# A change to a kernel

A Trainium2 kernel in raw Bass. Each change is traced through the code before it is run; then its result is given, and at the end why.

## The inputs

From the reference program:

~~~python
D_MODEL = 1024
BATCH = 1
SEQ = 512
DEPTH = 2
N_A_LAYERS = DEPTH // 2
N_B_LAYERS = DEPTH - N_A_LAYERS
CONV_KERNEL = 31
HEAD_DIM = 64
N_HEADS = D_MODEL // HEAD_DIM
DILATED_GROUPS = ((128, 1), (512, 4), (2048, 16))
N_DGROUPS = len(DILATED_GROUPS)
GROUP_WIDTH = N_HEADS * HEAD_DIM
BLOCK = 128
ROPE_THETA = 10000.0
N_EXPERT_GROUPS = 4
EXPERTS_PER_GROUP = 4
N_EXPERTS = N_EXPERT_GROUPS * EXPERTS_PER_GROUP
TOP_K_INNER = 2
D_EXPERT = D_MODEL // 2
EPS = 1e-6
kernel_name = "yoco_conformer_dilated_attn_hmoe"
_drawn_inputs = setup_inputs
def setup_inputs(seed: int = 0) -> dict:
    key = jax.random.key(seed)
    ks = jax.random.split(key, 24)
    f32 = jnp.float32
    D = D_MODEL
    def nrm(k, shape, fan_in):
        return jax.random.normal(k, shape, f32) * (fan_in ** -0.5)
    def gain(k, shape):
        return 1.0 + 0.05 * jax.random.normal(k, shape, f32)
    def bias(k, shape):
        return 0.02 * jax.random.normal(k, shape, f32)
    return {
        "x": jax.random.normal(ks[0], (BATCH, SEQ, D), f32),
        "a_norm": gain(ks[1], (N_A_LAYERS, D)),
        "a_w_in": nrm(ks[2], (N_A_LAYERS, D, 2 * D), D),
        "a_b_in": bias(ks[3], (N_A_LAYERS, 2 * D)),
        "a_w_dw": nrm(ks[4], (N_A_LAYERS, CONV_KERNEL, D), CONV_KERNEL),
        "a_b_dw": bias(ks[5], (N_A_LAYERS, D)),
        "a_ln_g": gain(ks[6], (N_A_LAYERS, D)),
        "a_ln_b": bias(ks[7], (N_A_LAYERS, D)),
        "a_w_out": nrm(ks[8], (N_A_LAYERS, D, D), D),
        "a_b_out": bias(ks[9], (N_A_LAYERS, D)),
        "kv_norm": gain(ks[10], (D,)),
        "w_kv": nrm(ks[11], (D, 2 * N_DGROUPS * GROUP_WIDTH), D),
        "b_norm": gain(ks[12], (N_B_LAYERS, D)),
        "b_w_q": nrm(ks[13], (N_B_LAYERS, D, N_DGROUPS * GROUP_WIDTH), D),
        "b_w_o": nrm(ks[14], (N_B_LAYERS, GROUP_WIDTH, D), GROUP_WIDTH),
        "ffn_norm": gain(ks[15], (DEPTH, D)),
        "router_group": nrm(ks[16], (DEPTH, D, N_EXPERT_GROUPS), D),
        "router_expert": nrm(ks[17], (DEPTH, N_EXPERT_GROUPS, D, EXPERTS_PER_GROUP), D),
        "w_gate": nrm(ks[18], (DEPTH, N_EXPERTS, D, D_EXPERT), D),
        "w_up": nrm(ks[19], (DEPTH, N_EXPERTS, D, D_EXPERT), D),
        "w_down": nrm(ks[20], (DEPTH, N_EXPERTS, D_EXPERT, D), D_EXPERT),
        "final_norm": gain(ks[21], (D,)),
    }
def setup_inputs(seed=0):
    import zlib
    import numpy as np
    out = dict(_drawn_inputs(seed))
    spreads = {}
    factors = {'kv_norm': 3.571, 'b_norm': 8.0}
    for name, (base, spread) in spreads.items():
        noise = np.random.default_rng([zlib.crc32(name.encode()), seed]).standard_normal(out[name].shape)
        drawn = base * np.exp(spread * noise) if base else spread * noise
        out[name] = __import__('jax').numpy.asarray(drawn.astype(out[name].dtype))
    for name, factor in factors.items():
        out[name] = (out[name] * factor).astype(out[name].dtype)
    return out
~~~

## The kernel

This version passes the check below. Parts that the changes do not touch are left out, as marked.

~~~python
from contextlib import ExitStack
import concourse.bass as bass
from concourse import mybir
ALU = mybir.AluOpType
ACT = mybir.ActivationFunctionType
AX = mybir.AxisListType.X
F32 = mybir.dt.float32
F32R = mybir.dt.float32r
BF16 = mybir.dt.bfloat16
U16 = mybir.dt.uint16
U32 = mybir.dt.uint32
I32 = mybir.dt.int32
P = 128
D = 1024
T = 512
NT = T // P
KT = D // P
CONV = 31
PAD = CONV - 1
HEAD = 64
NP_HEADS = D // HEAD // 2
NG = 3
E = 16
EG = 4
F = 512
FT = F // P
EPS = 1e-6
MAXC = T // P
XB = 8
# ... lines 30 to 38 left out
BY_BANDS = (1, 3, 5, 6, 7)
KV_ORDER = ([(1, 0), (0, 0), (1, 1), (1, 2), (0, 1)] + [(1, kt) for kt in range(3, KT)]
            + [(0, kt) for kt in range(2, KT)])
V_NORM = {"a": 0, "kv": 8, "q": 16, "f0": 24, "f1": 32}
NORM_COLS = 40
ROW_BANKS = ((5, 6), (7, 1))
# ... lines 45 to 49 left out
        self.eng, self.sem, self.n, self.base = eng, sem, 0, 0
# ... lines 51 to 53 left out
    def wait(self, back=0):
        self.eng.wait_ge(self.sem, self.base + self.n - back)
# ... lines 56 to 59 left out
        self.base = i * per + 0
# ... lines 61 to 63 left out
        self.base = 0
        self.n = self.saved + self.per * trips
class Count:
    def __init__(self, sem, keys, per):
        self.sem = sem
        self.before = {k: sum(per[:i]) for i, k in enumerate(keys)}
    def at(self, key, n):
        return self.before[key] + n
class Later:
# ... lines 73 to 79 stand in the diff
    y_dram = [nc.dram_tensor(f"y_dram{l}", (2 * T, D), F32).ap() for l in range(2)]
    u_dram = nc.dram_tensor("u_dram", (KT, P, T), F32).ap()
    c_dram = nc.dram_tensor("c_dram", (KT, P, T), F32).ap()
    x_dram = nc.dram_tensor("x_dram", (T, D), F32).ap()
    with ExitStack() as ctx:
# ... lines 85 to 88 left out
        base = (nc.sbuf_base + 63) // 64 * 64
        def at(name, kib, shape, dt=F32):
            return nc.alloc_sbuf_tensor_at(name, shape, dt, offset=base + int(kib * 1024))
# ... lines 92 to 94 left out
        WR = at("WR", 48, [P, 6 * 4096])
        WO = at("WO", 144, [P, KT, D])
        SC = at("SC", 176, [P, 7680])
        ident = at("ident_sb", 206, [P, P])
# ... lines 99 to 106 left out
        wgh, wuh = at("wgh", 16, [P, KT, F], F32R), at("wuh", 144, [P, KT, F], F32R)
        wgl = [at(f"wgl{b}", 48 + 16 * b, [P, KT, F], F32R) for b in range(2)]
        wul = [at(f"wul{b}", 80 + 16 * b, [P, KT, F], F32R) for b in range(2)]
        xgh = [at(f"xgh{b}", 160 + 4 * b, [P, KT, P], F32R) for b in range(2)]
        xgl = [at(f"xgl{b}", 168 + 4 * b, [P, KT, P], F32R) for b in range(2)]
# ... lines 112 to 131 left out
        PS = [ctx.enter_context(nc.psum_tensor(f"PS{b}", [P, 512], F32)) for b in range(8)]
# ... lines 133 to 183 left out
        wg = [cut(WR, b * 4096, KT, F) for b in range(2)]
        wu = [cut(WR, (2 + b) * 4096, KT, F) for b in range(2)]
        wd = [cut(WR, (4 + b) * 4096, FT, D) for b in range(2)]
        xg = [cut(SC, b * D, D) for b in range(2)]
        gain_row = cut(SC, 6144, D)
        sil = cut(SC, 4096, F)
        hid = cut(SC, 4608, F)
        hidT = cut(SC, 5120, FT, P)
        yst = [cut(SC, 5632 + b * D, D) for b in range(2)]
# ... lines 193 to 198 stand in the diff
            nonlocal o
            n = 1
            for d in dims:
                n *= d
            ap = cut(HTQf, o, *dims)
            o += n
            return ap.bitcast(dt) if dt != F32 else ap
# ... lines 206 to 230 left out
        rk = rs(2 * NT)
        ge = rs(2 * NT, MAXC + 1)
# ... lines 233 to 246 stand in the diff
        two_i = rs(2, dt=I32)
        parity = rs(4)
        slot_ids = rs(SLOTS, dt=U32)
# ... lines 250 to 259 left out
        spread_w = [rs(T) for _ in range(2)]
# ... lines 261 to 295 left out
        half = KT // 2
# ... lines 297 to 310 left out
        x_upd = Count(sem("x_upd"), norms, [0, 0, NT, 0, NT])
        v_steps, p_steps = sem("v_steps"), sem("p_steps")
        win_in = [sem(f"win_in{b}") for b in range(2)]
        u_mm, sig_done, glu_done, conv_mm, yph_done = (sem(s) for s in ("u_mm", "sig_done", "glu_done", "conv_mm", "yph_done"))
        lead_done = Count(sem("lead_done"), ("w_in", "w_out"), [KT, KT])
        wil_done, taps_done = sem("wil_done"), sem("taps_done")
# ... lines 317 to 319 left out
        bout_added, mean_mm, ln_d, ln_sq, var_mm = (sem(s) for s in ("bout_added", "mean_mm", "ln_d", "ln_sq", "var_mm"))
        ln_n, silu_done, wout_mm = (sem(s) for s in ("ln_n", "silu_done", "wout_mm"))
        silu_lead, silu_trail = sem("silu_lead"), sem("silu_trail")
# ... lines 323 to 341 left out
        wg_in = [[sem(f"wg_in{l}{b}") for b in range(2)] for l in L2]
        wu_in = [[sem(f"wu_in{l}{b}") for b in range(2)] for l in L2]
        wd_in = [[sem(f"wd_in{l}{b}") for b in range(2)] for l in L2]
        gate_mm = [sem(f"gate_mm{l}") for l in L2]
        up_mm = [sem(f"up_mm{l}") for l in L2]
        hT_mm = [sem(f"hT_mm{l}") for l in L2]
        down_mm = [sem(f"down_mm{l}") for l in L2]
        sil_done = [sem(f"sil_done{l}") for l in L2]
        hid_done = [sem(f"hid_done{l}") for l in L2]
        hidT_done = [sem(f"hidT_done{l}") for l in L2]
        y_done = [sem(f"y_done{l}") for l in L2]
        gh_done, gl_done, uh_done, ul_done, xh_done, xl_done, y_free = (
            [sem(f"{name}{l}") for l in L2] for name in ("gh_done", "gl_done", "uh_done", "ul_done", "xh_done", "xl_done", "y_free"))
        y_stored = [[sem(f"y_stored{l}{b}") for b in range(2)] for l in L2]
# ... lines 356 to 359 left out
        rope_ab_done, hi_done, oTh_done, oTl_done, x_spilled = (sem(s) for s in ("rope_ab_done", "hi_done", "oTh_done", "oTl_done", "x_spilled"))
        rope_done, v_done = (sem(s) for s in ("rope_done", "v_done"))
        s1_mm, max_done, row_mm, vT_done, v_mm = (sem(s) for s in ("s1_mm", "max_done", "row_mm", "vT_done", "v_mm"))
        s2_mm, exp_done, pv_mm, oT_done, wo_mm = (sem(s) for s in ("s2_mm", "exp_done", "pv_mm", "oT_done", "wo_mm"))
        fin_in, y_ready, out_stored = sem("fin_in"), sem("y_ready"), sem("out_stored")
        sum_mm = [Later(u_mm, KT), Later(conv_mm, len(BY_BANDS))]
# ... lines 366 to 371 stand in the diff
        def turned(ap):
            return ap.rearrange("p (s t) -> p s t", s=PH)
        HALVES = (slice(0, TP // 2), slice(TP // 2, TP))
        block = ctx.enter_context(nc.Block())
        @block.sync
        def _(sp):
            for n in range(NT):
                sp.dma_start(X[:, n, :], x[0, n * P:(n + 1) * P, :]).then_inc(x_in[n], 16)
            for b in range(2):
                sp.dma_start(w_in_sb[b].rearrange("p a b c -> p (a b c)"), a["w_in"][b]).then_inc(win_in[b], 16)
            def expert_load(l, j, b, dst, name, s):
                src = a[name][bass.ds(j, 1), :, :].rearrange("e p n -> (e p) n") if not isinstance(j, int) else a[name][j]
                sp.dma_start(dst[b].rearrange("p a b -> p (a b)"), src).then_inc(s[l][b], 16)
# ... lines 385 to 433 left out
            def moe_sp(l):
# ... lines 435 to 454 left out
                if l == 1:
                    expert_load(1, E + 1, 1, wd, "w_down", wd_in)
                sp.wait_ge(routed.sem, routed.at(l, 1))
# ... lines 458 to 474 stand in the diff
                for b in range(2):
                    sp.wait_ge(y_stored[l][b], last * 16)
                sp.wait_ge(y_cleared.sem, y_cleared.at(32 * (l + 1)))
                for n in range(NT):
                    if n == 2:
                        sp.wait_ge(gate_mm[l], 2 * last + two + 1)
# ... lines 481 to 484 left out
            sp.wait_ge(up_mm[0], 2 * last_0 + 1)
# ... lines 486 to 490 left out
                sp.wait_ge(x_upd.sem, x_upd.at("kv", n + 1))
                sp.dma_start(x_dram[n * P:(n + 1) * P, :], X[:, n, :]).then_inc(x_spilled, 16)
            sp.dma_start(rope_t[:, :, :], a["rope"]).then_inc(att_const, 16)
            sp.wait_ge(xT_ready.sem, xT_ready.at("kv", KT))
# ... lines 495 to 522 left out
        def _(pool):
# ... lines 524 to 541 left out
            def moe_pool(l):
# ... lines 543 to 554 left out
                for b in range(2):
                    nc.gpsimd.memset(xg[b], 0.0).then_inc(iota_done.sem, 1)
                nc.gpsimd.memset(zeros, 0.0).then_inc(iota_done.sem, 1)
                pool.wait_ge(iota_done.sem, iota_done.at(l, 5))
                def gather(b, n):
                    if not isinstance(n, int) or n > 0:
                        nc.gpsimd.tensor_copy(scol[b], src_ids[:, bass.ds(2 * n + b, 1)]).then_inc(scol_done[l], 1)
                        pool.wait_ge(xgT_mm[l][b], n)
                        pool.wait_ge(scol_done[l], 2 * n + (b - 1))
                    if b > 0 or not isinstance(n, int) or n > 0:
                        nc.gpsimd.tensor_tensor(idle[:, :], ident[:, 0:1], ident[:, 0:1], ALU.mult)
# ... lines 566 to 571 stand in the diff
                    nc.gpsimd.tensor_tensor(idle[:, :], ident[:, 0:1], ident[:, 0:1], ALU.mult)
                    pool.indirect_dma_start(y_dram[l], bass.IndirectOffsetOnAxis(ap=dcol[b], axis=0), yst[b], None,
                                            bounds_check=2 * T - 1, oob_is_err=False).then_inc(y_stored[l][b], 16)
# ... lines 575 to 578 left out
                last = pool.value_load(last_i[0:1, 0:1], min_val=E // 2 - 1, max_val=(E + XB) // 2 - 1)
                before = pool.value_load(last_i[0:1, 1:2], min_val=E // 2 - 2, max_val=(E + XB) // 2 - 2)
                def clear(b):
                    nc.gpsimd.tensor_copy(zcol[b], slot_ids[:, bass.ds(2 * last + b, 1)]).then_inc(p_steps, 1)
                    steps.n += 1
                    steps.wait()
                    nc.gpsimd.tensor_tensor(idle[:, :], ident[:, 0:1], ident[:, 0:1], ALU.mult)
                    pool.indirect_dma_start(y_dram[l], bass.IndirectOffsetOnAxis(ap=zcol[b], axis=0), zeros, None,
                                            bounds_check=2 * T - 1, oob_is_err=False).then_inc(y_cleared.sem, 16)
                def stored(n):
                    for b in range(2):
# ... lines 590 to 607 stand in the diff
                pair(before, False)
                stored(last)
            moe_pool(0)
            pool.wait_ge(xn_ready.sem, xn_ready.at("kv", NT))
# ... lines 612 to 618 left out
            def turning_sums(i):
                for t in range(6):
                    dst, g = (Qh, t) if t < 3 else (Kh, t - 3)
# ... lines 622 to 636 left out
        def _(act):
# ... lines 638 to 757 left out
            def moe_act(l):
                rows_norm_act(l)
# ... lines 760 to 837 stand in the diff
                if used is not None:
                    act.wait_ge(unit_mm, used)
                nc.scalar.activation(wh[:, s, :], wraw[:, s, :], ACT.Copy).then_inc(wh_done, 1)
# ... lines 841 to 898 left out
        def _(dve):
# ... lines 900 to 939 left out
                dve.wait_ge(lead_done.sem, lead_done.at("w_in", c + 1))
# ... lines 941 to 1087 left out
            def add_stored(n, l):
                dve.wait_ge(x_in[n], 48 * (l + 1))
                steps.step(V.scalar_tensor_tensor(X[:, n, :], yq[n][0], wt[0][:, n, :], X[:, n, :], ALU.mult, ALU.add))
                V.scalar_tensor_tensor(X[:, n, :], yq[n][1], wt[1][:, n, :], X[:, n, :], ALU.mult, ALU.add).then_inc(y_added.sem, 1)
            def add_sum(n, h):
                cols = slice(h * 512, (h + 1) * 512)
                return V.tensor_tensor(X[:, n, cols], X[:, n, cols], PS[SUM_BANKS[(2 * n + h) % 4]][:, :], ALU.add)
# ... lines 1095 to 1101 left out
                dve.wait_ge(x_upd.sem, x_upd.at(("kv", "out")[l], n + 1))
# ... lines 1103 to 1225 left out
            def moe_dve(l):
                routing(l)
                def trail(raw, hi, lo, lead_done, done, m, qs=range(2)):
                    for q in qs:
                        kts = slice(q * KT // 2, (q + 1) * KT // 2)
                        dve.wait_ge(lead_done, 2 * m + (q + 1))
# ... lines 1232 to 1243 stand in the diff
                mixing_weights(l)
# ... lines 1245 to 1252 stand in the diff
                        return ap.rearrange("p (n o) -> p n o", o=1).to_broadcast([P, NT, P])
                    to = spread_w[b].rearrange("p (n r) -> p n r", n=NT)
                    steps.step(V.scalar_tensor_tensor(mix[b], col, last2[:, b:b + 1], wt_all, ALU.is_equal, ALU.mult))
                    steps.mark(V.tensor_tensor(to, rk_hot[:, 0:NT, :], over_rows(mix[b][:, 0:NT]), ALU.mult))
                    steps.step(V.tensor_tensor(part, rk_hot[:, NT:, :], over_rows(mix[b][:, NT:]), ALU.mult))
                    if b == 0:
# ... lines 1259 to 1307 stand in the diff
            rows_norm_dve(0, wout_mm)
            two_0 = moe_dve(0)
            def trailing(s, m):
                dve.wait_ge(wh_done, m)
                V.tensor_tensor(wl[:, s, :], wraw[:, s, :], wh[:, s, :].bitcast(F32), ALU.subtract).then_inc(wl_done, 1)
# ... lines 1313 to 1315 left out
            def pair_dve(i):
                for t in range(6):
                    tab = 2 if t < 3 else 0
                    src = PS[t % 2]
# ... lines 1320 to 1387 left out
        def _(pe):
# ... lines 1389 to 1555 left out
            def moe_pe(l):
# ... lines 1557 to 1568 left out
                keep_busy(l, "rows")
# ... lines 1570 to 1582 stand in the diff
                            pe.wait_ge(ready, 2 * m + (kt // (KT // 2) + 1))
                        M.matmul(dst, xgh[b][:, kt, :], hi[:, kt, :], start=kt == 0, stop=False)
# ... lines 1585 to 1668 stand in the diff
                pe.wait_ge(ht_dve.sem, ht_dve.at("kv", KV_ORDER.index((q, kt)) + 1))
            def pair_pe(i):
# ... lines 1671 to 1674 left out
                for t in range(6):
                    hi, lo, g = (HQh, HQl, t) if t < 3 else (HTh, HTl, t - 3)
                    if t == 3:
                        pe.wait_ge(ht_act.sem, ht_act.at("kv", 2 * KT))
                        pe.wait_ge(ht_dve.sem, ht_dve.at("kv", 2 * KT))
# ... lines 1680 to 1815 left out
    ident = np.eye(P, dtype=np.float32)
# ... lines 1817 to 1856 left out
    kv = f["w_kv"].reshape(P, KT, 2, NG, NP_HEADS, P)
# ... lines 1858 to 1877 left out
~~~

## The check

Each version is built for the chip and then run in the instruction-level simulator with its race detector on. The run must end, and the outputs must be finite and agree with the reference within bounds. A version can fail by a data race, a semaphore race, a deadlock, NaN or inf, wrong values, a read of memory that it has not written, or a refusal by the build. The simulator fills memory that was never written with NaN and refuses most reads of bytes that still belong to an earlier tile.

## Change 1, to the kernel above

~~~diff
--- before.py
+++ after.py
@@ -73,7 +73,7 @@
     def __init__(self, sem, base):
         self.sem, self.base = sem, base
     def at(self, n):
-        return self.base + n
+        return n + self.base
 def build_program(nc, a):
     x, out = a["x"], a["out"]
     xn_dram = [nc.dram_tensor(f"xn_dram{l}", (T, D), F32).ap() for l in range(2)]
@@ -193,6 +193,9 @@
         rt = cut(SC, 7680 - KT * (EG + E), KT, EG + E)
         yq = [[cut((SC, HTf)[n // 2], (2 * (n % 2) + k) * D, D) for k in range(2)] for n in range(NT)]
         zeros = cut(SC, 2 * D, D)
+        wdh = at("wdh", 184, [P, FT, 512], F32R)
+        wdl = [at(f"wdl{b}", 112 + 16 * b, [P, FT, D], F32R) for b in range(2)]
+        hTh = at("hTh", 196, [P, FT, P], F32R)
         SUM_BANKS = (5, 7, 0, 1)
         o = 0
         def rs(*dims, dt=F32):
@@ -233,14 +236,15 @@
         inblk = rs(2 * NT, MAXC)
         col4 = rs(2 * NT, MAXC)
         col = rs(2 * NT)
+        hTl = at("hTl", 32 + o / 256, [P, FT, P], F32R)
         hr = rs(2 * NT, E)
         big = rs16(2 * NT * MAXC * E).rearrange("p (a b c) -> p a b c", a=2 * NT, b=MAXC)
+        match = rs(XB, MAXC - 1, E)
         over = rs(MAXC - 1, E)
         pos = cs(MAXC * E // 2).bitcast(BF16).rearrange("p (a b) -> p a b", a=MAXC)
         nover = rs(1)
         gadd = rs(2 * NT)
         half4 = rs(4)
-        match = rs(XB, MAXC - 1, E)
         blk_e = rs(E + XB, dt=I32)
         blk_f = rs(XB)
         last_i = rs(2, dt=I32)
@@ -366,6 +370,10 @@
         sum_add = [Later(glu_done, KT), Later(ln_d, KT)]
         spread_set = Later(ln_n, KT + 1)
         spread_mm, spread_sb = Later(var_mm, KT), Later(sig_done, KT)
+        hTh_done = [Later(wil_done, KT), Later(v_done, 3 * NP_HEADS)]
+        dh_done = [Later(silu_trail, KT), Later(hi_done, 2 * NP_HEADS)]
+        dl_done = [Later(bout_added, NT), Later(oTl_done, KT)]
+        down_half = [Later(yph_done, len(BY_BANDS)), Later(vT_done, 3 * NP_HEADS)]
         y_added, y_cleared = Later(taps_done, len(BY_TAPS)), Later(sem("y_cleared"), 0)
         def in_phases(ap):
             return ap.rearrange("p (t s) -> p s t", s=PH)
@@ -458,17 +466,32 @@
                 last = sp.value_load(last_i[0:1, 0:1], min_val=E // 2 - 1, max_val=(E + XB) // 2 - 1)
                 two = sp.value_load(two_i[0:1, 0:1], min_val=0, max_val=1)
                 before = sp.value_load(last_i[0:1, 1:2], min_val=E // 2 - 2, max_val=(E + XB) // 2 - 2)
-                def expert_loads(i, bs, uses):
-                    for b in bs:
-                        j = sp.value_load(blk_e[0:1, bass.ds(2 * i + b, 1)], min_val=0, max_val=E - 1) + l * E
-                        for dst, name, s, used in ((wg, "w_gate", wg_in, gate_mm), (wu, "w_up", wu_in, up_mm), (wd, "w_down", wd_in, down_mm)):
-                            sp.wait_ge(used[l], uses + b)
-                            expert_load(l, j, b, dst, name, s)
-                with sp.Fori(1, last) as i:
-                    expert_loads(i, (0, 1), 2 * i - 1)
-                expert_loads(last, (0,), 2 * before + 1)
+                def expert_of(i, b):
+                    return sp.value_load(blk_e[0:1, bass.ds(2 * i + b, 1)], min_val=0, max_val=E - 1) + l * E
+                def gate_up_loads(i, b, uses):
+                    j = expert_of(i, b)
+                    sp.wait_ge(gate_mm[l], uses + b)
+                    expert_load(l, j, b, wg, "w_gate", wg_in)
+                    sp.wait_ge(up_mm[l], uses + b)
+                    expert_load(l, j, b, wu, "w_up", wu_in)
+                def down_load(i, b, uses):
+                    j = expert_of(i, b)
+                    sp.wait_ge(down_mm[l], uses + b)
+                    expert_load(l, j, b, wd, "w_down", wd_in)
+                gate_up_loads(1, 0, 1)
+                gate_up_loads(1, 1, 1)
+                down_load(1, 0, 1)
+                with sp.Fori(2, last) as i:
+                    gate_up_loads(i, 0, 2 * i - 1)
+                    down_load(i - 1, 1, 2 * i - 3)
+                    gate_up_loads(i, 1, 2 * i - 1)
+                    down_load(i, 0, 2 * i - 1)
+                gate_up_loads(last, 0, 2 * before + 1)
+                down_load(before, 1, 2 * before - 1)
+                down_load(last, 0, 2 * before + 1)
                 with sp.If(two > 0):
-                    expert_loads(last, (1,), 2 * before + 1)
+                    gate_up_loads(last, 1, 2 * before + 1)
+                    down_load(last, 1, 2 * before + 1)
                 if l == 1:
                     sp.wait_ge(gate_mm[1], 2 * last + two + 1)
                     sp.dma_start(fin_g, a["final_norm"].to_broadcast([P, D])).then_inc(fin_in, 16)
@@ -566,6 +589,8 @@
                     pool.indirect_dma_start(xg[b], None, xn_dram[l], bass.IndirectOffsetOnAxis(ap=scol[b], axis=0),
                                             bounds_check=T - 1, oob_is_err=False).then_inc(gathered[l][b], 16)
                 def scatter(b, n):
+                    if not isinstance(n, int):
+                        pool.wait_ge(y_stored[l][b], n * 16)
                     nc.gpsimd.tensor_copy(dcol[b], slot_ids[:, bass.ds(2 * n + b, 1)]).then_inc(dcol_done[l], 1)
                     pool.wait_ge(y_done[l], 2 * n + (b + 2))
                     pool.wait_ge(dcol_done[l], 2 * n + (b + 1))
@@ -590,18 +615,16 @@
                         pool.wait_ge(y_stored[l][b], n * 16)
                     nc.gpsimd.tensor_tensor(spare[:, 7:8], ident[:, 0:1], ident[:, 0:1], ALU.mult).then_inc(y_free[l], 1)
                 def pair(i, more):
-                    if not isinstance(i, int):
-                        stored(i)
                     for b in range(2):
                         if more:
                             pool.wait_ge(gathered[l][b], (i + 2) * 16)
                             gather(b, i + 2)
                         scatter(b, i)
                 for b in range(2):
+                    clear(b)
+                for b in range(2):
                     pool.wait_ge(gathered[l][b], 16)
                     gather(b, 1)
-                for b in range(2):
-                    clear(b)
                 pair(0, True)
                 with pool.Fori(1, before) as i:
                     pair(i, True)
@@ -760,78 +783,101 @@
                 act.wait_ge(gdiff.sem, gdiff.at(l, 1))
                 nc.scalar.activation(gexp, gexp, ACT.Exp).then_inc(gexp_done.sem, 1)
                 nc.scalar.activation(pick, pick, ACT.Exp).then_inc(gexp_done.sem, 1)
-                def lead(src, dst, w_in, done, n):
+                def lead(src, dst, w_in, done, n, qs=range(2)):
                     act.wait_ge(w_in, n * 16)
-                    for q in range(2):
+                    for q in qs:
                         kts = slice(q * KT // 2, (q + 1) * KT // 2)
                         nc.scalar.activation(dst[:, kts, :], src[:, kts, :], ACT.Copy).then_inc(done, 1)
-                def gate_lead(b, n, used):
+                def gate_lead(b, n, used, qs=range(2)):
                     if used is not None:
                         act.wait_ge(gate_mm[l], used)
-                    lead(wg[b], wgh, wg_in[l][b], gh_done[l], n)
+                    lead(wg[b], wgh, wg_in[l][b], gh_done[l], n, qs)
                 def up_lead(b, n, used):
                     if used is not None:
                         act.wait_ge(up_mm[l], used)
                     lead(wu[b], wuh, wu_in[l][b], uh_done[l], n)
-                def rows_lead(b, n):
+                def rows_lead(b, n, banks=0):
                     act.wait_ge(xgT_mm[l][b], n)
                     for q in range(2):
-                        nc.scalar.activation(xgh[b][:, 4 * q:4 * q + 4, :], PS[ROW_BANKS[b][q]][:, :].rearrange("p (a b) -> p a b", a=4),
+                        nc.scalar.activation(xgh[b][:, 4 * q:4 * q + 4, :], PS[ROW_BANKS[banks][q]][:, :].rearrange("p (a b) -> p a b", a=4),
                                              ACT.Copy).then_inc(xh_done[l], 1)
                 gate_lead(0, 1, None)
                 up_lead(0, 1, None)
                 for b in range(2):
-                    rows_lead(b, 1)
+                    rows_lead(b, 1, b)
                 act.wait_ge(routed.sem, routed.at(l, 1))
                 two = act.value_load(two_i[0:1, 0:1], min_val=0, max_val=1)
                 last = act.value_load(last_i[0:1, 0:1], min_val=E // 2 - 1, max_val=(E + XB) // 2 - 1)
-                def pair(i, more):
-                    def silu_gate(b):
-                        act.wait_ge(gate_mm[l], 2 * i + (b + 1))
-                        act.wait_ge(hid_done[l], 2 * i + (b + 1))
-                        nc.scalar.activation(sil, PS[0][:, :], ACT.Silu).then_inc(sil_done[l], 1)
+                before = act.value_load(last_i[0:1, 1:2], min_val=E // 2 - 2, max_val=(E + XB) // 2 - 2)
+                def silu_gate(i, c):
+                    act.wait_ge(gate_mm[l], 2 * i + (c + 1))
+                    act.wait_ge(hid_done[l], 2 * i + (c + 1))
+                    nc.scalar.activation(sil, PS[0][:, :], ACT.Silu).then_inc(sil_done[l], 1)
+                def down_lead(h, i, b):
+                    nc.scalar.activation(wdh[:, :, :], wd[b][:, :, h * 512:(h + 1) * 512], ACT.Copy).then_inc(dh_done[l].sem, 1)
+                def split_block(i, c):
+                    p, n = (c - 1) % 2, (c + 1) % 2
+                    act.wait_ge(hT_mm[l], 2 * i + c)
+                    nc.scalar.activation(hTh[:, :, :].rearrange("p a b -> p (a b)"), PS[2][:, :], ACT.Copy).then_inc(hTh_done[l].sem, 1)
+                    act.wait_ge(wd_in[l][p], (i + 1) * 16)
+                    if isinstance(i, int) and i == 0 and c == 1:
+                        act.wait_ge(y_cleared.sem, y_cleared.at(32 * (l + 1)))
+                    down_lead(0, i, p)
+                    silu_gate(i, c)
+                    gate_lead(n, i + 2, None, [0])
+                    act.wait_ge(down_half[l].sem, down_half[l].at(2 * i + c))
+                    down_lead(1, i, p)
+                    gate_lead(n, i + 2, None, [1])
+                    if not isinstance(i, int):
+                        act.wait_ge(y_stored[l][p], i * 16)
+                    nc.scalar.activation(yst[p][:, 0:512], PS[3][:, :], ACT.Copy)
+                    rows_lead(n, i + 2)
+                    up_lead(n, i + 2, 2 * i + (c + 1))
+                    act.wait_ge(down_mm[l], 2 * i + c)
+                    nc.scalar.activation(yst[p][:, 512:1024], PS[4][:, :], ACT.Copy).then_inc(y_done[l], 1)
+                silu_gate(0, 0)
+                gate_lead(1, 1, 1)
+                up_lead(1, 1, 1)
+                for c in (1, 2):
+                    split_block(0, c)
+                with act.Fori(1, before) as i:
+                    for c in (1, 2):
+                        split_block(i, c)
+                split_block(before, 1)
+                rows_lead(1, before + 2, 1)
+                act.wait_ge(down_mm[l], 2 * before + 2)
+                act.wait_ge(y_stored[l][1], before * 16)
+                nc.scalar.activation(yst[1][:, 0:512], PS[3][:, :], ACT.Copy)
+                nc.scalar.activation(yst[1][:, 512:1024], PS[4][:, :], ACT.Copy).then_inc(y_done[l], 1)
+                def last_pair(i):
                     def store_y(b):
-                        to = yst[b] if more else yst[0]
                         act.wait_ge(down_mm[l], 2 * i + (b + 1))
-                        act.wait_ge(y_free[l], i + 1)
-                        nc.scalar.activation(to[:, 0:512], PS[3][:, :], ACT.Copy)
-                        nc.scalar.activation(to[:, 512:1024], PS[4][:, :], ACT.Copy).then_inc(y_done[l], 1)
-                    silu_gate(0)
-                    if more:
+                        act.wait_ge(y_free[l], 2)
+                        nc.scalar.activation(yst[0][:, 0:512], PS[3][:, :], ACT.Copy)
+                        nc.scalar.activation(yst[0][:, 512:1024], PS[4][:, :], ACT.Copy).then_inc(y_done[l], 1)
+                    silu_gate(i, 0)
+                    def copy_hidT(b):
+                        act.wait_ge(hT_mm[l], 2 * i + (b + 1))
+                        if b == 1:
+                            act.wait_ge(down_mm[l], 2 * i + 1)
+                        nc.scalar.activation(hidT.rearrange("p a b -> p (a b)"), PS[2][:, :], ACT.Copy).then_inc(hidT_done[l], 1)
+                    with act.If(two > 0):
                         gate_lead(1, i + 1, 2 * i + 1)
                         up_lead(1, i + 1, 2 * i + 1)
-                        silu_gate(1)
-                        gate_lead(0, i + 2, 2 * i + 2)
-                        rows_lead(0, i + 2)
-                        up_lead(0, i + 2, 2 * i + 2)
-                        store_y(0)
-                        rows_lead(1, i + 2)
+                        silu_gate(i, 1)
+                    copy_hidT(0)
+                    act.wait_ge(spread_mm.sem, spread_mm.at(l + 1))
+                    nc.scalar.activation(spread_w[0], PS[5][:, :], ACT.Copy).then_inc(spread_sb.sem, 1)
+                    store_y(0)
+                    with act.If(two > 0):
+                        copy_hidT(1)
+                        act.wait_ge(y_done[l], 2 * i + 2)
+                        nc.scalar.activation(yst[1], yst[0], ACT.Copy)
+                        nc.scalar.activation(spread_w[1], PS[5][:, :], ACT.Copy).then_inc(hidT_done[l], 1)
+                        act.wait_ge(hidT_done[l], 2 * i + 3)
+                        nc.scalar.activation(spread_w[0], PS[6][:, :], ACT.Copy)
                         store_y(1)
-                    else:
-                        def copy_hidT(b):
-                            act.wait_ge(hT_mm[l], 2 * i + (b + 1))
-                            if b == 1:
-                                act.wait_ge(down_mm[l], 2 * i + 1)
-                            nc.scalar.activation(hidT.rearrange("p a b -> p (a b)"), PS[2][:, :], ACT.Copy).then_inc(hidT_done[l], 1)
-                        with act.If(two > 0):
-                            gate_lead(1, i + 1, 2 * i + 1)
-                            up_lead(1, i + 1, 2 * i + 1)
-                            silu_gate(1)
-                        copy_hidT(0)
-                        act.wait_ge(spread_mm.sem, spread_mm.at(l + 1))
-                        nc.scalar.activation(spread_w[0], PS[5][:, :], ACT.Copy).then_inc(spread_sb.sem, 1)
-                        store_y(0)
-                        with act.If(two > 0):
-                            copy_hidT(1)
-                            act.wait_ge(y_done[l], 2 * i + 2)
-                            nc.scalar.activation(yst[1], yst[0], ACT.Copy)
-                            nc.scalar.activation(spread_w[1], PS[5][:, :], ACT.Copy).then_inc(hidT_done[l], 1)
-                            act.wait_ge(hidT_done[l], 2 * i + 3)
-                            nc.scalar.activation(spread_w[0], PS[6][:, :], ACT.Copy)
-                            store_y(1)
-                with act.Fori(0, last) as i:
-                    pair(i, True)
-                pair(last, False)
+                last_pair(last)
             moe_act(0)
             def leading(s, n, m, used):
                 act.wait_ge(wu_raw[s], n)
@@ -1232,12 +1278,12 @@
                         V.tensor_tensor(lo[:, kts, :], raw[:, kts, :], hi[:, kts, :].bitcast(F32), ALU.subtract).then_inc(done, 1)
                 def gate_trail(b, m, qs=range(2)):
                     trail(wg[b], wgh, wgl[b], gh_done[l], gl_done[l], m, qs)
-                def up_trail(b, m):
-                    trail(wu[b], wuh, wul[b], uh_done[l], ul_done[l], m)
-                def rows_trail(b, m):
+                def up_trail(b, m, qs=range(2)):
+                    trail(wu[b], wuh, wul[b], uh_done[l], ul_done[l], m, qs)
+                def rows_trail(b, m, banks=0):
                     for q in range(2):
                         dve.wait_ge(xh_done[l], 2 * m + (q + 1))
-                        ins = V.tensor_tensor(xgl[b][:, 4 * q:4 * q + 4, :], PS[ROW_BANKS[b][q]][:, :].rearrange("p (a b) -> p a b", a=4),
+                        ins = V.tensor_tensor(xgl[b][:, 4 * q:4 * q + 4, :], PS[ROW_BANKS[banks][q]][:, :].rearrange("p (a b) -> p a b", a=4),
                                               xgh[b][:, 4 * q:4 * q + 4, :].bitcast(F32), ALU.subtract)
                     ins.then_inc(xl_done[l], 1)
                 gate_trail(0, 0, [0])
@@ -1245,8 +1291,9 @@
                 rows_trail(0, 0)
                 two = dve.value_load(two_i[0:1, 0:1], min_val=0, max_val=1)
                 last = dve.value_load(last_i[0:1, 0:1], min_val=E // 2 - 1, max_val=(E + XB) // 2 - 1)
+                before = dve.value_load(last_i[0:1, 1:2], min_val=E // 2 - 2, max_val=(E + XB) // 2 - 2)
                 gate_trail(0, 0, [1])
-                rows_trail(1, 1)
+                rows_trail(1, 1, 1)
                 up_trail(0, 0)
                 def place_last(b):
                     def over_rows(ap):
@@ -1259,49 +1306,60 @@
                         steps.step(V.tensor_tensor(to, to, part, ALU.add))
                     else:
                         V.tensor_tensor(to, to, part, ALU.add).then_inc(spread_set.sem, 1)
-                def pair(i, more):
-                    def hidden(b):
-                        dve.wait_ge(sil_done[l], 2 * i + (b + 1))
-                        dve.wait_ge(up_mm[l], 2 * i + (b + 1))
-                        V.tensor_tensor(hid, PS[1][:, :], sil, ALU.mult).then_inc(hid_done[l], 1)
-                    def copy_hidT(b):
-                        dve.wait_ge(hT_mm[l], 2 * i + (b + 1))
-                        if b == 1:
-                            dve.wait_ge(down_mm[l], 2 * i + 1)
-                        V.tensor_copy(hidT.rearrange("p a b -> p (a b)"), PS[2][:, :]).then_inc(hidT_done[l], 1)
-                    if more:
+                def hidden(i, c):
+                    dve.wait_ge(sil_done[l], 2 * i + (c + 1))
+                    dve.wait_ge(up_mm[l], 2 * i + (c + 1))
+                    V.tensor_tensor(hid, PS[1][:, :], sil, ALU.mult).then_inc(hid_done[l], 1)
+                def down_trail(h, i, c):
+                    cols = slice(h * 512, (h + 1) * 512)
+                    b = (c - 1) % 2
+                    dve.wait_ge(dh_done[l].sem, dh_done[l].at(4 * i + (2 * c - 1 + h)))
+                    V.tensor_tensor(wdl[b][:, :, cols], wd[b][:, :, cols], wdh[:, :, :].bitcast(F32), ALU.subtract).then_inc(dl_done[l].sem, 1)
+                def split_block(i, c, between=None):
+                    n, m = (c + 1) % 2, 2 * i + (c + 1)
+                    dve.wait_ge(hTh_done[l].sem, hTh_done[l].at(2 * i + c))
+                    V.tensor_tensor(hTl[:, :, :].rearrange("p a b -> p (a b)"), PS[2][:, :],
+                                    hTh[:, :, :].rearrange("p a b -> p (a b)").bitcast(F32), ALU.subtract).then_inc(hidT_done[l], 1)
+                    down_trail(0, i, c)
+                    gate_trail(n, m, [0])
+                    down_trail(1, i, c)
+                    gate_trail(n, m, [1])
+                    hidden(i, c)
+                    rows_trail(n, m)
+                    up_trail(n, m, [0])
+                    if between is not None:
+                        between()
+                    up_trail(n, m, [1])
+                def copy_hidT():
+                    dve.wait_ge(hT_mm[l], 2 * before + 2)
+                    V.tensor_copy(hidT.rearrange("p a b -> p (a b)"), PS[2][:, :]).then_inc(hidT_done[l], 1)
+                gate_trail(1, 1)
+                hidden(0, 0)
+                up_trail(1, 1)
+                with dve.Fori(0, before) as i:
+                    for c in (1, 2):
+                        split_block(i, c)
+                split_block(before, 1, copy_hidT)
+                rows_trail(1, 2 * before + 3, 1)
+                def last_pair(i):
+                    steps.wait()
+                    for b in range(2):
+                        place_last(b)
+                    with dve.If(two > 0):
                         gate_trail(1, 2 * i + 1)
-                        hidden(0)
+                    hidden(i, 0)
+                    with dve.If(two > 0):
                         up_trail(1, 2 * i + 1)
-                        copy_hidT(0)
-                        gate_trail(0, 2 * i + 2)
-                        rows_trail(0, 2 * i + 2)
-                        hidden(1)
-                        copy_hidT(1)
-                        up_trail(0, 2 * i + 2)
-                        rows_trail(1, 2 * i + 3)
-                        dve.wait_ge(down_mm[l], 2 * i + 2)
-                    else:
-                        steps.wait()
-                        for b in range(2):
-                            place_last(b)
-                        with dve.If(two > 0):
-                            gate_trail(1, 2 * i + 1)
-                        hidden(0)
-                        with dve.If(two > 0):
-                            up_trail(1, 2 * i + 1)
-                            hidden(1)
+                        hidden(i, 1)
+                    for n in range(NT):
+                        add_stored(n, l)
+                    dve.wait_ge(y_added.sem, y_added.at((l + 1) * NT))
+                    with dve.If(two > 0):
                         for n in range(NT):
-                            add_stored(n, l)
-                        dve.wait_ge(y_added.sem, y_added.at((l + 1) * NT))
-                        with dve.If(two > 0):
-                            for n in range(NT):
-                                for h in range(2):
-                                    dve.wait_ge(sum_mm[l].sem, sum_mm[l].at(2 * n + h + 1))
-                                    add_sum(n, h).then_inc(sum_add[l].sem, 1)
-                with dve.Fori(0, last) as i:
-                    pair(i, True)
-                pair(last, False)
+                            for h in range(2):
+                                dve.wait_ge(sum_mm[l].sem, sum_mm[l].at(2 * n + h + 1))
+                                add_sum(n, h).then_inc(sum_add[l].sem, 1)
+                last_pair(last)
                 return two
             dve.wait_ge(bout_added, NT)
             routing_tables(0)
@@ -1570,13 +1628,14 @@
                 pe.wait_ge(routed.sem, routed.at(l, 1))
                 two = pe.value_load(two_i[0:1, 0:1], min_val=0, max_val=1)
                 last = pe.value_load(last_i[0:1, 0:1], min_val=E // 2 - 1, max_val=(E + XB) // 2 - 1)
-                def transpose_rows(b, n):
+                before = pe.value_load(last_i[0:1, 1:2], min_val=E // 2 - 2, max_val=(E + XB) // 2 - 2)
+                def transpose_rows(b, n, banks=0):
                     pe.wait_ge(gathered[l][b], n * 16)
                     for kt in range(KT):
-                        ins = M.transpose(PS[ROW_BANKS[b][kt // 4]][:, (kt % 4) * P:(kt % 4 + 1) * P], xg[b][:, kt::KT], ident[:, :])
+                        ins = M.transpose(PS[ROW_BANKS[banks][kt // 4]][:, (kt % 4) * P:(kt % 4 + 1) * P], xg[b][:, kt::KT], ident[:, :])
                     ins.then_inc(xgT_mm[l][b], 1)
                 for b in range(2):
-                    transpose_rows(b, 1)
+                    transpose_rows(b, 1, b)
                 def project(dst, b, m, hi, lo, ready):
                     for kt in range(KT):
                         if kt % (KT // 2) == 0:
@@ -1585,84 +1644,105 @@
                         M.matmul(dst, xgh[b][:, kt, :], lo[:, kt, :], start=False, stop=False)
                         ins = M.matmul(dst, xgl[b][:, kt, :], hi[:, kt, :], start=False, stop=kt == KT - 1)
                     return ins
-                def pair(i, more):
-                    def gate(b):
-                        if b == 1:
-                            pe.wait_ge(sil_done[l], 2 * i + 1)
-                        for kt in range(KT):
-                            if kt % half == 0:
-                                pe.wait_ge(xh_done[l], 4 * i + (2 * b + kt // half + 1))
-                                pe.wait_ge(gl_done[l], 4 * i + (2 * b + kt // half + 1))
-                            M.matmul(PS[0][:, :], xgh[b][:, kt, :], wgh[:, kt, :], start=kt == 0, stop=False)
-                            M.matmul(PS[0][:, :], xgh[b][:, kt, :], wgl[b][:, kt, :], start=False, stop=False)
-                        pe.wait_ge(xl_done[l], 2 * i + (b + 1))
-                        for kt in range(KT):
-                            ins = M.matmul(PS[0][:, :], xgl[b][:, kt, :], wgh[:, kt, :], start=False, stop=kt == KT - 1)
-                        ins.then_inc(gate_mm[l], 1)
-                    def up(b):
-                        if b == 0:
-                            pe.wait_ge(xl_done[l], 2 * i + 2)
-                        project(PS[1][:, :], b, 2 * i + b, wuh, wul[b], ul_done[l]).then_inc(up_mm[l], 1)
-                    def transpose_hidden(b):
-                        pe.wait_ge(hid_done[l], 2 * i + (b + 2))
+                def gate(i, c):
+                    b = c % 2
+                    if c > 0:
+                        pe.wait_ge(sil_done[l], 2 * i + c)
+                    for kt in range(KT):
+                        if kt % half == 0:
+                            pe.wait_ge(xh_done[l], 4 * i + (2 * c + kt // half + 1))
+                            pe.wait_ge(gl_done[l], 4 * i + (2 * c + kt // half + 1))
+                        M.matmul(PS[0][:, :], xgh[b][:, kt, :], wgh[:, kt, :], start=kt == 0, stop=False)
+                        M.matmul(PS[0][:, :], xgh[b][:, kt, :], wgl[b][:, kt, :], start=False, stop=False)
+                    pe.wait_ge(xl_done[l], 2 * i + (c + 1))
+                    for kt in range(KT):
+                        ins = M.matmul(PS[0][:, :], xgl[b][:, kt, :], wgh[:, kt, :], start=False, stop=kt == KT - 1)
+                    ins.then_inc(gate_mm[l], 1)
+                def up(i, c):
+                    if c == 0:
+                        pe.wait_ge(xl_done[l], 2 * i + 2)
+                    project(PS[1][:, :], c % 2, 2 * i + c, wuh, wul[c % 2], ul_done[l]).then_inc(up_mm[l], 1)
+                def transpose_hidden(i, c):
+                    pe.wait_ge(hid_done[l], 2 * i + (c + 2))
+                    for ft in range(FT):
+                        ins = M.transpose(PS[2][:, ft * P:(ft + 1) * P], hid[:, ft::FT], ident[:, :])
+                    ins.then_inc(hT_mm[l], 1)
+                def down(i, b):
+                    pe.wait_ge(wd_in[l][b], (i + 1) * 16)
+                    pe.wait_ge(hidT_done[l], 2 * i + (b + 1))
+                    pe.wait_ge(y_done[l], 2 * i + (b + 1))
+                    for h in range(2):
                         for ft in range(FT):
-                            ins = M.transpose(PS[2][:, ft * P:(ft + 1) * P], hid[:, ft::FT], ident[:, :])
-                        ins.then_inc(hT_mm[l], 1)
-                    def down(b):
-                        pe.wait_ge(wd_in[l][b], (i + 1) * 16)
-                        pe.wait_ge(hidT_done[l], 2 * i + (b + 1))
-                        pe.wait_ge(y_done[l], 2 * i + (b + 1))
+                            ins = M.matmul(PS[3 + h][:, :], hidT[:, ft, :], wd[b][:, ft, h * 512:(h + 1) * 512],
+                                           start=ft == 0, stop=ft == FT - 1)
+                    ins.then_inc(down_mm[l], 1)
+                def split_down(h, i, c):
+                    b, to = (c - 1) % 2, PS[3 + h][:, :]
+                    pe.wait_ge(dh_done[l].sem, dh_done[l].at(4 * i + (2 * c - 1 + h)))
+                    if h == 0:
+                        pe.wait_ge(hidT_done[l], 2 * i + c)
+                        pe.wait_ge(y_done[l], 2 * i + c)
+                    for ft in range(FT):
+                        M.matmul(to, hTh[:, ft, :], wdh[:, ft, :], start=ft == 0, stop=False)
+                        M.matmul(to, hTl[:, ft, :], wdh[:, ft, :], start=False, stop=False)
+                    pe.wait_ge(dl_done[l].sem, dl_done[l].at(4 * i + (2 * c - 1 + h)))
+                    for ft in range(FT):
+                        ins = M.matmul(to, hTh[:, ft, :], wdl[b][:, ft, h * 512:(h + 1) * 512], start=False, stop=ft == FT - 1)
+                    if h == 0:
+                        ins.then_inc(down_half[l].sem, 1)
+                    else:
+                        ins.then_inc(down_mm[l], 1)
+                def split_block(i, c):
+                    gate(i, c)
+                    transpose_rows((c + 1) % 2, i + 2)
+                    split_down(0, i, c)
+                    up(i, c)
+                    split_down(1, i, c)
+                    transpose_hidden(i, c)
+                gate(0, 0)
+                up(0, 0)
+                transpose_hidden(0, 0)
+                with pe.Fori(0, before) as i:
+                    for c in (1, 2):
+                        split_block(i, c)
+                split_block(before, 1)
+                transpose_rows(1, before + 2, 1)
+                down(before, 1)
+                def last_pair(i):
+                    gate(i, 0)
+                    up(i, 0)
+                    with pe.If(two > 0):
+                        gate(i, 1)
+                    transpose_hidden(i, 0)
+                    pe.wait_ge(spread_set.sem, spread_set.at(l + 1))
+                    for b in range(2):
+                        for n in range(NT):
+                            ins = M.transpose(PS[5 + b][:, n * P:(n + 1) * P], spread_w[b][:, n * P:(n + 1) * P], ident[:, :])
+                    ins.then_inc(spread_mm.sem, 1)
+                    with pe.If(two > 0):
+                        up(i, 1)
+                    down(i, 0)
+                    def sum_rows(b, n, h):
+                        return M.matmul(PS[SUM_BANKS[(2 * n + h) % 4]][:, :], spread_w[b][:, n * P:(n + 1) * P],
+                                        yst[b][:, h * 512:(h + 1) * 512], start=True, stop=True).then_inc(sum_mm[l].sem, 1)
+                    pe.wait_ge(spread_sb.sem, spread_sb.at(l + 1))
+                    with pe.If(two > 0):
+                        transpose_hidden(i, 1)
+                        down(i, 1)
+                        pe.wait_ge(hidT_done[l], 2 * i + 3)
+                        for n in range(NT):
+                            for h in range(2):
+                                if n >= 2:
+                                    pe.wait_ge(sum_add[l].sem, sum_add[l].at(2 * (n - 2) + h + 1))
+                                sum_rows(1, n, h)
+                    pe.wait_ge(y_done[l], 2 * i + two + 2)
+                    pe.wait_ge(sum_add[l].sem, 2 * NT * two + sum_add[l].at(0))
+                    for n in range(NT):
+                        if n >= 2:
+                            pe.wait_ge(x_upd.sem, x_upd.at(("kv", "out")[l], n - 1))
                         for h in range(2):
-                            for ft in range(FT):
-                                ins = M.matmul(PS[3 + h][:, :], hidT[:, ft, :], wd[b][:, ft, h * 512:(h + 1) * 512],
-                                               start=ft == 0, stop=ft == FT - 1)
-                        ins.then_inc(down_mm[l], 1)
-                    gate(0)
-                    up(0)
-                    if more:
-                        gate(1)
-                        transpose_hidden(0)
-                        transpose_rows(0, i + 2)
-                        up(1)
-                        down(0)
-                        transpose_hidden(1)
-                        transpose_rows(1, i + 2)
-                        down(1)
-                    else:
-                        with pe.If(two > 0):
-                            gate(1)
-                        transpose_hidden(0)
-                        pe.wait_ge(spread_set.sem, spread_set.at(l + 1))
-                        for b in range(2):
-                            for n in range(NT):
-                                ins = M.transpose(PS[5 + b][:, n * P:(n + 1) * P], spread_w[b][:, n * P:(n + 1) * P], ident[:, :])
-                        ins.then_inc(spread_mm.sem, 1)
-                        with pe.If(two > 0):
-                            up(1)
-                        down(0)
-                        def sum_rows(b, n, h):
-                            return M.matmul(PS[SUM_BANKS[(2 * n + h) % 4]][:, :], spread_w[b][:, n * P:(n + 1) * P],
-                                            yst[b][:, h * 512:(h + 1) * 512], start=True, stop=True).then_inc(sum_mm[l].sem, 1)
-                        pe.wait_ge(spread_sb.sem, spread_sb.at(l + 1))
-                        with pe.If(two > 0):
-                            transpose_hidden(1)
-                            down(1)
-                            pe.wait_ge(hidT_done[l], 2 * i + 3)
-                            for n in range(NT):
-                                for h in range(2):
-                                    if n >= 2:
-                                        pe.wait_ge(sum_add[l].sem, sum_add[l].at(2 * (n - 2) + h + 1))
-                                    sum_rows(1, n, h)
-                        pe.wait_ge(y_done[l], 2 * i + two + 2)
-                        pe.wait_ge(sum_add[l].sem, 2 * NT * two + sum_add[l].at(0))
-                        for n in range(NT):
-                            if n >= 2:
-                                pe.wait_ge(x_upd.sem, x_upd.at(("kv", "out")[l], n - 1))
-                            for h in range(2):
-                                sum_rows(0, n, h)
-                with pe.Fori(0, last) as i:
-                    pair(i, True)
-                pair(last, False)
+                            sum_rows(0, n, h)
+                last_pair(last)
             moe_pe(0)
             norm_pe("kv")
             def prepared(q, kt):
~~~

### Trace

1. The hunks, in order.
- `Later.at`: operand order only.
- Buffers: `wdh` (184 KiB, 8 KiB), `wdl[b]` (112+16b, 16 KiB each), `hTh` (196, 2 KiB). `hTl` (2 KiB) sits at 32+o/256, and `match` moves next to `hr` and `big`.
- Four `Later` pairs on used semaphores: `hTh_done`, `dh_done`, `dl_done`, `down_half`.
- SP: gate/up loads separated from down loads.
- Pool: `scatter` gains its own `y_stored` wait, `pair` loses `stored(i)`, `clear` moves ahead of `gather(b, 1)`.
- ACT, DVE, PE: software-pipelined `split_block(i, c)`. Rows use banks 5 and 6 except the first block 1 and the last block.

2. Space. WR starts at 48, so `wd[b]` is at 112+16b. `wdl[b]` overlays it exactly and is written in place. SC starts at 176: `xg` 176-184, `zeros` 184-188, `sil` 192-194, `hid` 194-196, `hidT` 196-198, `yst` 198-206. So `wdh` (184-192) overlays `zeros`, and `hTh` is exactly `hidT`. `hTl` is 512 words: `hr` 8·16=128, `big` 512 two-byte elements=256 words, and the first 128 of `match`'s 384. `blk_e`, `last_i`, `two_i`, `slot_ids` and `spread_w` come later, outside it. No total grows.

3. Does anything read `hr`, `big` or `match` after `hTl` is written? DVE writes `hTl` after `routing(l)` and `mixing_weights(l)`. `place_last` names `mix`, `col`, `last2`, `wt_all`, `spread_w`, `rk_hot`, `part`, none of the three. The definitions of several are left out. By the printed names it closes.

4. `wdh` against `zeros`. ACT: `if isinstance(i, int) and i == 0 and c == 1: act.wait_ge(y_cleared.sem, y_cleared.at(32 * (l + 1)))`, before `down_lead(0, i, p)`. Two clears of 16 give 32 per layer, and the Trainium skill (DMA page) says the full count means the data has landed. `clear` now precedes `gather(b, 1)` and waits only on `steps`, so ACT cannot starve. Closed.

5. `wdh` against `yq[0..1]`, SC words 0-4095. SP waits `y_stored[l][b]` at `last * 16`. The last stored block is 2·before+1, whose `down(before, 1)` follows every `wdh` read on PE, and the skill (TensorE page) says matmuls complete in program order. Closed.

6. PE/ACT/DVE counts, block k=2i+c, down of block k-1. Trip (0,1): `hT_mm`≥1, `hTh_done` 1, `hidT_done` 1, `dh_done` 4i+2c-1+h = 1 then 2, `dl_done` likewise, `down_half` 1, `down_mm` 1. Trip (0,2): dh 3,4. Middle (3,1): dh 13,14 after 12 from six blocks. Last (before,1): dh 4·before+1,+2. All match: one increment per half on `dh_done` and `dl_done`, one per block on the others.

7. Is `wdh` overwritten too early? Half 0 follows `act.wait_ge(hT_mm[l], 2 * i + c)`, whose transposes follow `split_down(1, ...)` of the previous block. That in turn waited `dl_done`, so DVE had read it. Half 1 follows `down_half.at(2 * i + c)`, again after `dl_done`. `hTh` and `hTl` have the same `hT_mm` guard. Closed.

8. In-place `wdl`: DVE's half 0 overwrites columns 0-511 after `dh_done`; ACT later reads columns 512-1023 raw. Disjoint. PE reads each `wdl` half after its `dl_done`.

9. Row banks. Blocks now share 5 and 6. `gate(i, c)` waits `xh_done` to 4i+2c+2 and `xl_done` 2i+c+1, so both readers of block k are through before `transpose_rows((c + 1) % 2, i + 2)`. The first block 1 uses (7,1); `up(0,0)` writes PS1 only after `xl_done`≥2. The last `transpose_rows(1, before + 2, 1)` writes PS1 after `transpose_hidden` waited for `hidden(before,1)`. `up(last,0)` then waits `xl_done` 2·last+2. Closed.

10. PS2: `split_down` waits `hidT_done` 2i+c before the next transposes. PS3 and PS4: `y_done` ≥2i+c, with its one initial increment implied by the old `2 * i + (b + 1)`. ACT reads PS3 after `down_half` while PE fills PS4, another bank. PS0: `gate` with c>0 waits `sil_done` 2i+c. Closed.

11. `xgh`/`xgl` reuse: `rows_lead(n, i+2)` overwrites block k-1's rows after `hT_mm`≥2i+c, so `up` of block k-1 is done. `wgh` is rewritten after `silu_gate` waited `gate_mm` 2i+c+1; `wuh` after `up_mm` 2i+c+1. Closed.

12. `yst`: ACT waits `y_stored[l][p]` i·16 before writing for i≥1. Pool's `scatter` waits the same count before rewriting `dcol[b]`, so each semaphore has one DMA in flight. `y_done` after block 0 is 2, which `scatter(0,0)` wants.

13. `y_free`: old waits ran 1..last+1 with `last` calls of `stored`, so one initial increment exists in unprinted code. Now 1 plus `stored(last)` gives 2, matching `act.wait_ge(y_free[l], 2)`. Does the first `yst` write lose a guard over `gain_row`? ACT passed `routed`, and its data came through the gather of `xn_dram` rows, produced by the norm. If the first increment guards `gain_row`, that chain orders it; its location is left out.

14. SP by hand. Block loads: (1,0) wait gate/up 1, (1,1) wait 2, down (1,0) wait `down_mm` 1. Trip i=2: gate (2,0) wait 3, down (1,1) wait 2, gate (2,1) wait 4, down (2,0) wait 3. Consumers: trip (0,1) wants `wg_in[0]` 32; (0,2) wants `wg_in[1]` 32; (1,1) wants `wd_in[0]` 32 and `wg_in[0]` 48; (1,2) wants `wd_in[1]` 32. Each load waits on an earlier block than its user's. The tail gives gate (last,0), down (before,1), down (last,0), optional (last,1). With before≥6 no range is inverted.

15. Cycle check within a trip. ACT: hTh, half 0, silu, gate lead 0, `down_half`, half 1, lead 1, rows, up lead, `down_mm`. PE: gate, rows, down 0, up, down 1, hidden transpose. DVE: hTl, trail 0, gate trail 0, trail 1, gate trail 1, hidden, rows, up. `down_half` needs DVE's trail 0, which is issued before anything that needs `down_half`. `hidden(i,c)` needs `up`, which follows down 0. Pool: `gather(0,2)` needs `xgT_mm[0]`≥2, met in (0,1); `scatter(0,0)` needs only (0,1)'s store; `gather(1,2)` is reached before (1,2). No cycle.

16. Epilogue. `copy_hidT` on DVE waits `hT_mm` 2·before+2, after the last `hTh` read, and brings `hidT_done` to 2·last. `down(before,1)` wants exactly that. It sits between the two up trails, whose leads need only `up(before,1)`. ACT stores block 2·before+1, so `y_done` is 2·before+3 as `scatter(1,before)` wants. ACT's `copy_hidT(0)` then makes 2·last+1 for `down(last,0)`.

17. Reused semaphores. Bases KT, NT, `len(BY_BANDS)`, 24, 16, KT must equal the earlier totals; the incrementing lines are mostly left out. `dve.wait_ge(bout_added, NT)` before `routing_tables(0)` fits base NT. The added `value_load`s on SP cost registers; the Trainium skill does not say how many exist. Neither gives a printed fault.

18. Legality: ACT and DVE read PSUM and write SBUF; DVE's `hTl` op takes one PSUM input; matmul halves are 512 columns, one bank. Dropping the low×low product is of second order.

19. Forecast: a pass. The riskiest access is `wdh` over `zeros`, closed by the `y_cleared` wait. Remaining risk lies in unprinted semaphore totals and in the routing scratch under `hTl`.

Verdict before the run: it passes the check (chance of passing: 79 in 100).

### Result

The version passed the check.

## Why change 1 passed

A near version failed with a data race:

~~~text
RaceCondition: Single-core race (core 0)
WRITE(HTQ_51) without proper synchronization with prior op READ(HTQ_51) that updates y_stored00 to 16, but this WRITE only waited on y_stored00 >= 0.
Prior Instruction I-1162 :  PL DMACopy out=[dt.float32@y_dram0_set:[[1024, 1024], [1, 1024]]] in=[dt.float32@SC_54_set+5632:[[7680, 128], [1, 1024]], dt.uint32@HTQ_51_set+2227:[[4096, 128], [1, 1]], R[Pool_val_1023_1160]] queue=qPoolDynamic mode=Copy oob_is_err=False cce_op=AluOpType.bypass single_packet=False ant_dge_precooked=False  update:S[y_stored00]+=16
[cut]
~~~

From that version to this one:

~~~diff
--- before.py
+++ after.py
@@ -590,4 +590,6 @@
                                             bounds_check=T - 1, oob_is_err=False).then_inc(gathered[l][b], 16)
                 def scatter(b, n):
+                    if not isinstance(n, int):
+                        pool.wait_ge(y_stored[l][b], n * 16)
                     nc.gpsimd.tensor_copy(dcol[b], slot_ids[:, bass.ds(2 * n + b, 1)]).then_inc(dcol_done[l], 1)
                     pool.wait_ge(y_done[l], 2 * n + (b + 2))
~~~

The easiest break is the reuse of `dcol[b]`. `scatter` copies offsets into it, then `indirect_dma_start` reads them. The change removes `stored(i)` from `pair`, which in the passing kernel waited for `y_stored[l][b]` at `n * 16` before the next scatters. What replaces it is `pool.wait_ge(y_stored[l][b], n * 16)`, ahead of the `tensor_copy` into `dcol[b]`.

The near version differs by that wait alone. Its message names prior read I-1162, a DMA from SC+5632 (`yst[0]`) to `y_dram0` with offsets at HTQ+2227, updating `y_stored00` to 16. The write waited only for 0. The write is likely the `dcol[0]` copy of the next scatter: the message does not print its instruction.

ACT's wait `act.wait_ge(y_stored[l][p], i * 16)` cannot cover it. That guards `yst`, and Pool waits on `y_done` only after the copy.

The count is right: before scatter n, n earlier DMAs have given 16n, and n = 0 has none to wait for. The rule comes from the message; the Trainium skill's DMA page adds that only the full completion count means the transfer is done. A chip run without the wait is not run.

The trace in hindsight. The forecast was right. Step 12 decided it: it names the `scatter` wait before rewriting `dcol[b]`.

Step 15 is false in "`scatter(0,0)` needs only (0,1)'s store": it also waits `dcol_done` at 1. Step 16 is false in "whose leads need only `up(before,1)`": `lead` also waits `wu_in[l][b]` at n·16. Neither alters the verdict, since Pool's own copy and SP's load supply them.

Steps 3, 13 and 17 rested on left-out lines: scratch definitions, the first `y_free` increment, the `Later` totals. The pass settles these for the simulated run, as it does the build's acceptance of the added `value_load`s.

To carry over. When a shared completion wait is taken out of a loop, list every buffer it guarded, including the offset column an indirect DMA reads, and check that a wait still precedes each rewrite.
